# A change to a kernel

A Trainium2 kernel in raw Bass. Each change is traced through the code before it is run; then its result is given, and at the end why.

## The inputs

From the reference program:

~~~python
D_MODEL = 1024
BATCH = 1
SEQ = 512
DEPTH = 2
N_EVEN = (DEPTH + 1) // 2
N_ODD = DEPTH // 2
RMS_EPS = 1e-6
ROPE_THETA = 10000.0
Q_BLOCK = 128
GRID_W = 64
D_FF = 2816
A_HEADS = 4
A_DH = 64
A_QK = A_HEADS * 2 * A_DH
A_V = A_HEADS * 2 * A_DH
B_HEADS = 8
B_DH = 64
B_W = B_HEADS * B_DH
NA_ROWS = 8
NA_COLS = 16
C_WIDTH = 512
C_BLOCKS = 8
C_BW = C_WIDTH // C_BLOCKS
CONV_W = 4
RG_C = 8.0
D_HEADS = 8
D_NOPE = 64
D_ROPE = 32
D_VDIM = 64
D_Q_RANK = 256
D_KV_RANK = 128
EVEN_IN = 2 * A_QK + A_V + 3 * B_W
EVEN_MIX = A_V + B_W
ODD_IN = 2 * C_WIDTH + D_Q_RANK + D_KV_RANK + D_ROPE
ODD_MIX = C_WIDTH + D_HEADS * D_VDIM
kernel_name = "hybrid_diff_na_rglru_mla_encoder"
~~~

The reference program's inputs, by name, type and shape:

~~~text
x: float32 [1, 512, 1024]
ffn1_norm: float32 [2, 1024]
ffn1_wg: float32 [2, 1024, 2816]
ffn1_wu: float32 [2, 1024, 2816]
ffn1_wd: float32 [2, 2816, 1024]
mix_norm: float32 [2, 1024]
ffn2_norm: float32 [2, 1024]
ffn2_wg: float32 [2, 1024, 2816]
ffn2_wu: float32 [2, 1024, 2816]
ffn2_wd: float32 [2, 2816, 1024]
final_norm: float32 [1024]
ev_w_in: float32 [1, 1024, 3072]
ev_w_out: float32 [1, 1024, 1024]
diff_lam: float32 [1, 4, 64]
diff_subln: float32 [1, 128]
na_rpb: float32 [1, 8, 15, 31]
od_w_in: float32 [1, 1024, 1440]
od_w_out: float32 [1, 1024, 1024]
conv_w: float32 [1, 4, 512]
conv_b: float32 [1, 512]
rg_wa: float32 [1, 2, 8, 64, 64]
rg_ba: float32 [1, 2, 512]
rg_wx: float32 [1, 2, 8, 64, 64]
rg_bx: float32 [1, 2, 512]
rg_lam: float32 [1, 2, 512]
mla_gq: float32 [1, 256]
mla_gkv: float32 [1, 128]
mla_wuq: float32 [1, 256, 768]
mla_wukv: float32 [1, 128, 1024]
~~~

## The kernel

This version passes the check below. Parts that the changes do not touch are left out, as marked.

~~~python
from contextlib import ExitStack
import numpy as np
import concourse.bass as bass
from concourse import mybir
ACT = mybir.ActivationFunctionType
ALU = mybir.AluOpType
AX = mybir.AxisListType.X
F32 = mybir.dt.float32
F32R = mybir.dt.float32r
P = 128
SEQ, D, FF = 512, 1024, 2816
KD = D // P
TT = SEQ // P
NF = FF // P
PAIRS = NF // 2
UNIT = 2048
# ... lines 17 to 29 left out
NS = 3
WARM = 14
RP = PAIRS - NS
HALF = SEQ // 2
S1, S2, S3, S4 = range(4)
A11, A12, A21, A22 = range(4, 8)
B11, B21, B22 = range(4, 7)
STEPS = ((0, A11, B11), (0, A12, B21), (0, S2, S2), (0, S3, S3), (0, S1, S1), (0, S4, B22), (1, A11, B11),
         (0, A22, S4), (1, S2, S2), (1, A12, B21), (1, S1, S1), (1, S3, S3), (1, S4, B22), (1, A22, S4))
N_STEP = len(STEPS)
def build_trunk(nc, xT, units, gains, consts, colvec, lamvec, rpb, ident_d, perm_d, rope_a, rope_d, masks_d, last_gain, out):
    ctx = ExitStack()
    with ctx:
        def sem(name):
            return ctx.enter_context(nc.semaphore(name))
        def sb(name, shape, dt=F32, stack=ctx):
            return stack.enter_context(nc.sbuf_tensor(name, shape, dt))
        x = sb("x", [P, KD, SEQ])
        xg_mem = ExitStack()
        xgh = sb("xgh", [P, KD, SEQ], F32R, xg_mem)
        xgl = sb("xgl", [P, KD, SEQ], F32R, xg_mem)
        xg_mem.close()
        xg32 = sb("xg32", [P, 2 * KD, SEQ])
        raw = sb("raw", [P, 2, UNIT])
        wh = sb("wh", [P, 2, UNIT], F32R)
        wl = sb("wl", [P, 2, UNIT], F32R)
# ... lines 56 to 59 left out
        ones = sb("ones", [P, P])
        ident = sb("ident", [P, P])
        gain = sb("gain", [P, 7 * KD])
# ... lines 63 to 68 stand in the diff
        tmh_mem = sb("tmh", [P, 4 * 4 * HALF + 64], F32R, ffn_mem)
        tml_mem = sb("tml", [P, 4 * 4 * HALF + 64], F32R, ffn_mem)
        tmh, tml = (m[:, 0:16 * HALF].rearrange("p (t k n) -> p t k n", t=4, k=4) for m in (tmh_mem, tml_mem))
# ... lines 72 to 74 left out
        mc = sb("mc", [P, 2, 3, HALF], F32, ffn_mem)
# ... lines 76 to 83 left out
        ws = sb("ws", [P, 4, SEQ], F32, sum_mem)
        sum_mem.close()
        ash = sb("ash", [P, 2, SEQ], F32R, ffn_mem)
        asl = sb("asl", [P, 2, SEQ], F32R, ffn_mem)
# ... lines 88 to 176 left out
        ps = ctx.enter_context(nc.psum_tensor("ps", [P, 8, 512], F32))
        C_EPS, C_NLAM, C_KR = 0, 1, 2
        C_RN = 4
        C_NMX, C_SUM, C_CF = 12, 16, 24
        C_OSQ, C_REC = 88, 104
# ... lines 182 to 185 left out
        V_CW, V_CB, V_BA, V_BX, V_LAM, V_GQ, V_GKV, V_SUB = 0, 16, 20, 28, 36, 44, 46, 47
# ... lines 187 to 194 left out
        raw_in = [sem("raw_in0"), sem("raw_in1")]
        w_hi = sem("w_hi")
        w_lo = sem("w_lo")
        w_hi_part = sem("w_hi_part")
        w_lo_part = sem("w_lo_part")
        w_half = sem("w_half")
        x_new = sem("x_new")
# ... lines 202 to 213 left out
        s_sum = sem("s_sum")
        s_hi = sem("s_hi")
        s_lo = sem("s_lo")
# ... lines 217 to 222 stand in the diff
        y_done = sem("y_done")
        xt_done = sem("xt_done")
        xt_read = sem("xt_read")
# ... lines 226 to 231 left out
        def split_hi(act, c, p=0, n=UNIT):
            act.wait_ge(raw_in[c % 2], 16 * p + 16 * (c // 2 + 1))
            if c >= 2:
                act.wait_ge(w_half, 4 * p + 2 * (c - 1))
            nc.scalar.activation(wh[:, c % 2, 0:n], raw[:, c % 2, 0:n], ACT.Copy).then_inc(w_hi, 1)
        def split_lo(dve, c, p=0, n=UNIT):
            dve.wait_ge(w_hi, 2 * p + c + 1)
            nc.vector.tensor_tensor(wl[:, c % 2, 0:n], raw[:, c % 2, 0:n], wh[:, c % 2, 0:n].bitcast(F32),
                                    ALU.subtract).then_inc(w_lo, 1)
        def strip(buf, q):
            return buf.rearrange("p (m c) -> p m c", m=2)[:, :, q * 256:(q + 1) * 256]
        def start_act(act):
# ... lines 244 to 246 left out
            for q in range(4):
# ... lines 248 to 252 left out
                for b in (2 * q, 2 * q + 1):
                    nc.scalar.activation(xgh[:, b, :], x[:, b, :], ACT.Copy,
                                         scale=gain[:, b:b + 1]).then_inc(xg_hi, 1)
# ... lines 256 to 286 left out
        def split_lo_part(pool, c, q, nth):
# ... lines 288 to 292 left out
            ins = nc.gpsimd.tensor_tensor(wl[:, c % 2, quarter(q)], raw[:, c % 2, quarter(q)],
# ... lines 294 to 298 left out
        def three(dst, lh, ll, rh, rl, first, last, onto=False):
            nc.tensor.matmul(dst, lh, rh, start=first, stop=False, skip_group_check=onto)
            nc.tensor.matmul(dst, lh, rl, start=False, stop=False, skip_group_check=onto)
            return nc.tensor.matmul(dst, ll, rh, start=False, stop=last, skip_group_check=onto)
        def block_T(pe, dst, c, m, width=P, step=256, nt=KD, m_step=P):
# ... lines 304 to 309 left out
        def block_T2(pe, dsts, c, wait_x, step=256, m_step=P):
            s = c % 2
            for k in range(KD):
                if wait_x == 0 and k % 2 == 0:
                    if k < KD - 2:
                        pe.wait_ge(w_lo_part, k // 2 + 1)
                    else:
                        pe.wait_ge(w_lo, 1)
                if wait_x is not None:
                    pe.wait_ge(xg_lo, wait_x + k + 1)
                for m in range(2):
                    o = k * step + m * m_step
                    mm = three(dsts[m], wh[:, s, o:o + P], wl[:, s, o:o + P],
                               xgh[:, k, :], xgl[:, k, :], k == 0, k == KD - 1)
                    if k == KD - 1:
# ... lines 325 to 332 stand in the diff
                    dve.wait_ge(y_done, 7 * (n - 1) + b + 1)
                else:
# ... lines 335 to 341 stand in the diff
                    lo_x(dve, n, b)
        def lo_x(dve, n, b):
# ... lines 344 to 351 stand in the diff
                    act.wait_ge(x_new, 8 * (n - 1) + b + 1)
                else:
                    act.wait_ge(x_in[b // 2], 16)
                if n < 6 and b < held:
                    if b >= 6 and last_unit is not None:
                        act.wait_ge(w_half, 2 * (last_unit + 1))
                    nc.scalar.activation(xgh[:, b, :], x[:, b, :], ACT.Copy,
                                         scale=gain[:, n * KD + b:n * KD + b + 1]).then_inc(xg_hi, 1)
                if b == 0 and n:
                    act.wait_ge(ssum_done, n)
                if b == 1 and n:
                    act.wait_ge(sq_sum, 7 * n)
                if b >= 3:
                    act.wait_ge(sq_sum, 7 * n + b - 2)
                dst = acc[:, :] if b == 0 else sqt[:, b % 2, :]
                nc.scalar.activation(dst, x[:, b, :], ACT.Square).then_inc(sq_done, 1)
            for b in range(held, KD):
                act.wait_ge(w_half, 2 * (last_unit + 1))
                nc.scalar.activation(xgh[:, b, :], x[:, b, :], ACT.Copy,
                                     scale=gain[:, n * KD + b:n * KD + b + 1]).then_inc(xg_hi, 1)
# ... lines 372 to 391 left out
        def ffn_up_pe(pe, f, B, n, p):
# ... lines 393 to 405 left out
            if p:
                pe.wait_ge(a32_done, 22 * f + 2 * p)
            if p < NS - 1:
                for m in range(2):
                    block_T(pe, ps[:, 2 + m, :], c1, m, step=P, m_step=1024).then_inc(w_half, 1)
# ... lines 411 to 414 left out
        def slot(buf, B, j):
            q = j % 7
            half = B % 2 if q < 4 else 1 - B % 2
            return buf[:, half, (q % 4) * 512:(q % 4 + 1) * 512]
        def operand(B, j):
            x_, a, _ = STEPS[j]
            return ws[:, a, :] if a < A11 else raw[:, (B + x_) % 2, (a - A11) * 512:(a - A11 + 1) * 512]
# ... lines 422 to 427 left out
        def right_tiles(i):
            if i:
                return (b21h[:, :, :], b21l[:, :, :]) if i == 1 else (b22h[:, :, :], b22l[:, :, :])
# ... lines 431 to 450 stand in the diff
                pe.wait_ge(s_comb, combs - 4)
            if first and j == 0:
                pe.wait_ge(tg_done, 2 * NS * (f + 1))
            if first and j == 3:
                pe.wait_ge(a32_done, 22 * f + 2 * NS)
            if a == S2:
                pe.wait_ge(s_copy, copies + 1)
            if a == S1:
                pe.wait_ge(s_copy, copies + 2)
            if a == A22:
                pe.wait_ge(s_comb, combs + 2)
            bank = 4 * x_ + {A11: 0, S2: 0, S1: 0, A12: 1, S3: 2, A22: 2, S4: 3}[a]
            lh, ll = slot(wh, B, j), slot(wl, B, j)
# ... lines 464 to 466 left out
            mm.then_inc(*((w_half, 2) if j in (10, 13) else (s_prod, 1)))
# ... lines 468 to 470 left out
        def left_hi(act, f, B, r, j):
            x_, a, _ = STEPS[j]
            first = isinstance(r, int) and r == 0
# ... lines 474 to 476 left out
            elif not first:
                prod_wait(act, f, B, r - 1, j + 7)
# ... lines 479 to 485 stand in the diff
            ins.then_inc(w_hi if a == A22 else s_hi, 1)
        def left_lo(dve, f, B, r, j):
            x_, a, _ = STEPS[j]
            first = isinstance(r, int) and r == 0
            if a == A22:
                dve.wait_ge(w_hi, B + 2 * NS + 2 * r + x_ + 1)
            else:
                dve.wait_ge(s_hi, left_count(f, r, j) - (1 if first and j < 4 else 0))
            ins = nc.vector.tensor_tensor(slot(wl, B, j), operand(B, j), slot(wh, B, j).bitcast(F32), ALU.subtract)
            ins.then_inc(w_lo if a == A22 else s_lo, 1)
        def left_sum(dve, f, B, r, x_, i):
            first = isinstance(r, int) and r == 0
# ... lines 498 to 501 left out
            if i == 0:
                dve.wait_ge(raw_in[c % 2], 16 * r + 16 * (c // 2 + 1))
            if x_:
                dve.wait_ge(s_lo, left_count(f, r, (4, 2, 3, 5)[i]) - (1 if first and i in (1, 2) else 0))
# ... lines 506 to 512 stand in the diff
            prod_wait(act, f, B, r, j)
# ... lines 514 to 520 stand in the diff
            j = ((1, 4, 5, 7), (9, 11, 12, 13))[x_][i]
# ... lines 522 to 528 stand in the diff
                dst = tg[:, m, cols]
            else:
# ... lines 531 to 537 stand in the diff
        def prods_act(act, f, B, r, r_next, c_down=None):
            for j in range(N_STEP):
                if j in (0, 2, 4, 6, 8, 10):
                    copy_act(act, f, B, r, j)
                if j == 10 and r_next is None:
                    split_hi(act, c_down)
                if j == 6:
# ... lines 545 to 551 stand in the diff
                elif r_next is not None:
                    left_hi(act, f, B, r_next, j + 6 - N_STEP)
        def prods_dve(dve, f, B, r, r_next, c_down=None):
            for j in range(N_STEP):
# ... lines 556 to 562 left out
                if 8 <= j < 12 and r_next is not None:
                    left_sum(dve, f, B, r_next, 0, j - 8)
                if j + 5 < N_STEP:
# ... lines 566 to 578 stand in the diff
                else:
                    dve.wait_ge(s_sum, done + 2 * i - 3)
                nc.vector.tensor_tensor(tm32[:, dst], u, v, ALU.subtract).then_inc(s_sum, 1)
        def right_part(i):
# ... lines 583 to 592 stand in the diff
                act.wait_ge(xg_free, f + 1)
# ... lines 594 to 600 stand in the diff
            return (ash[:, k2, :], asl[:, k2, :]) if i % 2 == 0 else (tah[:, k2, :], tal[:, k2, :])
        def a_tile(i, k2, j=0):
            return a32[:, bass.ds(2 * i + 4 * j + k2, 1), :]
        def a_hi_act(act, f, i, j=0):
            for k2 in range(2):
                act.wait_ge(a32_done, 22 * f + 2 * i + 4 * j + k2 + 1)
                if i == 0 and k2 == 0 and isinstance(j, int):
                    act.wait_ge(s_lo, left_count(f, RP - 1, 12))
# ... lines 609 to 625 stand in the diff
                mm.then_inc(w_half, 1)
        def down_last_pe(pe, c, src):
            s = c % 2
            pe.wait_ge(w_lo, c + 1)
            for b in range(KD):
                for k2 in range(2):
                    o = k2 * D + b * P
                    mm = three(ps[:, b, :], wh[:, s, o:o + P], wl[:, s, o:o + P], *src(k2), False, k2 == 1)
                if b < KD - 1:
# ... lines 635 to 640 stand in the diff
            h, b = n // 4, n % 4 * 2
            tile = xg32[:, 0:KD, :].rearrange("p (j a) s -> p j (a s)", j=TT)
            return tile[:, 2 * h:2 * h + 2, b * P:(b + 2) * P]
# ... lines 644 to 649 left out
        def final_turn_pe(pe, n, f):
            h, b = n // 4, n % 4 * 2 + f
            pe.wait_ge(x_new, 8 * 5 + 8 * h + b + 1)
# ... lines 653 to 658 left out
        def final_pe(pe, c, src):
            s = c % 2
            pe.wait_ge(w_lo, c + 1)
# ... lines 662 to 704 left out
        def final_act(act):
            act.wait_ge(ssum_done, 6)
            act.wait_ge(w_half, 2 * U_FFN[3] + 4 * NS)
            act.dma_start(gain_row, last_gain.partition_broadcast(P)).then_inc(gain_in, 16)
            nc.scalar.activation(mc[:, 0, 0, 0:1], ones[:, 0:1], ACT.Sqrt)
            for h in range(2):
                for b in range(KD):
                    act.wait_ge(x_new, 8 * 5 + 8 * h + b + 1)
                    if h == 0 and b == 1:
                        act.wait_ge(sq_sum, 7 * 6)
                    if b >= 3:
                        act.wait_ge(sq_sum, 7 * 6 + 7 * h + b - 2)
                    dst = acc[:, tokens(h)] if b == 0 else sqt[:, b % 2, tokens(h)]
                    nc.scalar.activation(dst, x[:, b, tokens(h)], ACT.Square).then_inc(sq_done, 1)
                    if h and b == 3:
                        act.wait_ge(fnorm, 1)
                        nc.scalar.activation(col(C_OSQ, 2), ps[:, 0, 0:2], ACT.Sqrt, bias=col(C_EPS),
                                             scale=1.0 / D).then_inc(fnorm, 1)
                    if h and b == 4:
                        act.wait_ge(fnorm, 3)
                        final_scale_act(act, 0, 0, D).then_inc(out_a, 1)
                    if h and b >= 6:
                        ins = final_scale_act(act, 1, (b - 6) * SEQ, SEQ)
                        if b == 7:
                            ins.then_inc(out_a, 1)
            act.wait_ge(fnorm, 4)
            nc.scalar.activation(col(C_OSQ + 2, 2), ps[:, 4:6, 0:1].rearrange("p a o -> p (a o)"), ACT.Sqrt,
                                 bias=col(C_EPS), scale=1.0 / D).then_inc(fnorm, 1)
            act.wait_ge(fnorm, 6)
            final_scale_act(act, 3, 0, D).then_inc(out_a, 1)
# ... lines 735 to 738 left out
        def final_dve(dve, last_unit):
            for h in range(2):
                for b in range(KD):
                    if h == 0 or b < KD - 1:
                        dve.wait_ge(y_done, 7 * 6 - 7 + 8 * h + b + 1)
                    else:
                        dve.wait_ge(w_half, 2 * (last_unit + 1))
                    nc.vector.scalar_tensor_tensor(x[:, b, tokens(h)], ps[:, b, tokens(h)], 0.5, x[:, b, tokens(h)],
                                                   ALU.mult, ALU.add).then_inc(x_new, 1)
                    if h and b == 1:
                        dve.wait_ge(gain_in, 32)
                    if h and b:
                        final_read_dve(dve, b - 1)
                    if h and b == 3:
                        dve.wait_ge(fnorm, 2)
                        nc.vector.reciprocal(col(C_REC, 2), col(C_OSQ, 2)).then_inc(fnorm, 1)
            final_read_dve(dve, 7)
            dve.wait_ge(fnorm, 5)
            nc.vector.reciprocal(col(C_REC + 2, 2), col(C_OSQ + 2, 2)).then_inc(fnorm, 1)
            dve.wait_ge(fnorm, 6)
            dve.wait_ge(xt_read, 8)
            nc.vector.tensor_scalar(o_tile(2), o_tile(2), col(C_REC + 2), None, ALU.mult).then_inc(out_v, 1)
        def final_pool(pool):
            for h in range(2):
                for b in range(1, KD if h == 0 else KD - 1):
# ... lines 764 to 766 left out
                    nc.gpsimd.tensor_tensor(acc[:, tokens(h)], acc[:, tokens(h)], sqt[:, b % 2, tokens(h)],
                                            ALU.add).then_inc(sq_sum, 1)
        def ffn_pe(pe, f, B, n, last=False):
            for p in range(NS):
                ffn_up_pe(pe, f, B, n, p)
            prods_pe(pe, f, B, 0)
# ... lines 773 to 788 stand in the diff
                    split_hi(act, B + 2 * p + 1)
                if p == 0:
                    norm_act(act, n, 4)
# ... lines 792 to 808 left out
            with act.Fori(1, RP - 1) as r:
                prods_act(act, f, B, r, r + 1)
            c = B + 2 * PAIRS
# ... lines 812 to 827 stand in the diff
                                               rB[:, :], ALU.mult, ALU.mult).then_inc(xn_done, 1)
            if B:
                split_lo(dve, B + 1)
            norm_dve(dve, n)
            dve.wait_ge(rstd, n + 1)
            for p in range(NS):
                for m in range(2):
                    dve.wait_ge(w_half, 2 * (B + 2 * p) + m + 1)
                    if p:
                        dve.wait_ge(a32_done, 22 * f + 2 * p - 1 + m)
# ... lines 838 to 856 left out
                for m in range(2):
                    dve.wait_ge(w_half, 2 * (B + 2 * p + 1) + m + 1)
                    dve.wait_ge(s2_done, 2 * NS * f + 2 * p + m + 1)
                    nc.vector.tensor_tensor(a32[:, 2 * p + m, :], ps[:, 2 + m, :], sg[:, m, :],
                                            ALU.mult).then_inc(a32_done, 1)
# ... lines 862 to 869 left out
            with dve.Fori(1, RP - 1) as r:
                prods_dve(dve, f, B, r, r + 1)
# ... lines 872 to 887 stand in the diff
                pool.wait_ge(silu_done, 22 * f + m + 1)
                nc.gpsimd.tensor_tensor(sg[:, m % 2, :], sg[:, m % 2, :], rB[:, :], ALU.mult).then_inc(s2_done, 1)
# ... lines 890 to 2292 left out
        def _(dve):
# ... lines 2294 to 2305 left out
def unit_rows(w):
    n, d = w.shape
    return w.reshape(n // 256, 2, P, d).transpose(0, 2, 1, 3).reshape(-1, 2 * d)
def unit_quarters(w):
    return w.reshape(2, 4, P, 2, 512).transpose(0, 3, 2, 1, 4).reshape(-1, UNIT)
def padded(a):
    return np.concatenate([a, np.zeros((a.shape[0], UNIT - a.shape[1]), a.dtype)], axis=1)
# ... lines 2313 to 2321 stand in the diff
    inv = (1.0 / (np.float32(10000.0) ** (np.arange(0, dim, 2, dtype=np.float32) / np.float32(dim)))).astype(np.float32)
    ang = (inv[:, None] * np.arange(SEQ, dtype=np.float32)[None, :]).astype(np.float32)
    reps = 2 * (rows - first) // dim
# ... lines 2325 to 2342 left out
def kernel(**inputs):
# ... lines 2344 to 2347 left out
    parts = []
# ... lines 2349 to 2360 left out
    uq = np.concatenate([uq[:, :, 0:64].reshape(2 * P, 512), uq[:, [1, 3, 0, 2, 5, 7, 4, 6], 64:96].reshape(2 * P, 256)],
                        axis=1)
    uq = uq.reshape(2, P, 768).transpose(1, 0, 2).reshape(P, 1536)
    ukv = i["mla_wukv"][0].reshape(P, 8, 2, 64).transpose(0, 2, 1, 3).reshape(P, 1024)
# ... lines 2365 to 2371 stand in the diff
             i["ffn2_norm"][1], i["final_norm"]]
    taps = np.concatenate([channels(i["conv_w"][0, j]) for j in range(4)], axis=1)
    colvec = np.concatenate([taps, channels(i["conv_b"][0]), channels(i["rg_ba"][0].reshape(-1)),
# ... lines 2375 to 2396 left out
~~~

## The check

Each version is built for the chip and then run in the instruction-level simulator with its race detector on. The run must end, and the outputs must be finite and agree with the reference within bounds. A version can fail by a data race, a semaphore race, a deadlock, NaN or inf, wrong values, a read of memory that it has not written, or a refusal by the build. The simulator fills memory that was never written with NaN and refuses most reads of bytes that still belong to an earlier tile.

## Change 1, to the kernel above

~~~diff
--- before.py
+++ after.py
@@ -63,6 +63,9 @@
         cvec = sb("cvec", [P, 48])
         small = sb("small", [P, 136])
         sb("phase", [P, 16])
+        ring_mem = ExitStack()
+        ring = sb("ring", [P, 8, SEQ], F32R, ring_mem)
+        ring_mem.close()
         ffn_mem = ExitStack()
         a32 = sb("a32", [P, NF, SEQ], F32, ffn_mem)
         sb("tm_phase", [P, 48], F32, ffn_mem)
@@ -217,6 +220,7 @@
         s_prod = sem("s_prod")
         s_copy = sem("s_copy")
         s_comb = sem("s_comb")
+        x_part = sem("x_part")
         a32_done = sem("a32_done")
         a_hi = sem("a_hi")
         a_lo = sem("a_lo")
@@ -325,8 +329,8 @@
                         mm.then_inc(w_half, 1)
                 if wait_x is None and k == KD // 2 - 1:
                     mm.then_inc(xg_free, 1)
-        def finish_dve(dve, n, scale, last_unit, held=KD, split=None):
-            for b in range(KD):
+        def finish_dve(dve, n, scale, last_unit, held=KD, split=None, b0=0):
+            for b in range(b0, KD):
                 if b == KD // 2 and split is not None:
                     split_lo(dve, split)
                 if b < KD - 1:
@@ -335,7 +339,7 @@
                     dve.wait_ge(w_half, 2 * (last_unit + 1))
                 nc.vector.scalar_tensor_tensor(x[:, b, :], ps[:, b, :], scale, x[:, b, :],
                                                ALU.mult, ALU.add).then_inc(x_new, 1)
-                if b >= 1 and n < 6 and b <= held:
+                if b > b0 and n < 6 and b <= held:
                     lo_x(dve, n, b - 1)
             for b in range(held, KD) if held < KD else (KD - 1,):
                 if n < 6:
@@ -344,8 +348,8 @@
             dve.wait_ge(xg_hi, 8 * n + b + 1)
             nc.vector.scalar_tensor_tensor(xgl[:, b, :], x[:, b, :], gain[:, n * KD + b:n * KD + b + 1],
                                            xgh[:, b, :].bitcast(F32), ALU.mult, ALU.subtract).then_inc(xg_lo, 1)
-        def finish_act(act, n, last_unit=None, held=KD, split=None):
-            for b in range(KD):
+        def finish_act(act, n, last_unit=None, held=KD, split=None, blocks=range(KD)):
+            for b in blocks:
                 if b == KD // 2 and split is not None:
                     split_hi(act, split)
                 if n:
@@ -431,20 +435,20 @@
             return tuple(m[:, :, :].rearrange("p k s -> p (k s)")[:, 48:48 + 4 * HALF].rearrange("p (k n) -> p k n", k=4)
                          for m in (xgh, xgl))
         def left_count(f, r, j):
-            return (7 + 12 * RP) * f + 7 + 12 * r + j + 1 - (j >= 7)
+            return (38 + 12 * RP) * f + 7 + 12 * r + j + 1 - (j >= 7)
         def prod_wait(eng, f, B, r, j):
             if j in (10, 13):
                 eng.wait_ge(w_half, 2 * (B + 2 * NS + 2 * r) + (2 if j == 10 else 4))
             else:
-                eng.wait_ge(s_prod, 12 * RP * f + 12 * r + j + 1 - (j > 10))
+                eng.wait_ge(s_prod, (24 + 12 * RP) * f + 12 * r + j + 1 - (j > 10))
         def prod_pe(pe, f, B, r, j):
             x_, a, b = STEPS[j]
             first = isinstance(r, int) and r == 0
-            copies, combs = 6 * RP * f + 6 * r + 3 * x_, 8 * RP * f + 8 * r + 4 * x_
+            copies, combs = (12 + 6 * RP) * f + 6 * r + 3 * x_, (28 + 8 * RP) * f + 8 * r + 4 * x_
             if a == A22:
                 pe.wait_ge(w_lo, B + 2 * NS + 2 * r + x_ + 1)
             elif first and j < 2:
-                pe.wait_ge(s_lo, (7 + 12 * RP) * f + 11)
+                pe.wait_ge(s_lo, (38 + 12 * RP) * f + 11)
             else:
                 pe.wait_ge(s_lo, left_count(f, r, j))
             if a == A11 and not first:
@@ -479,7 +483,7 @@
             else:
                 act.wait_ge(w_half, 2 * (B + 2 * NS - (1 if j < 4 else 0)))
             if a < A11:
-                act.wait_ge(s_sum, (4 + 8 * RP) * f + 4 + 8 * r + 4 * x_ + a + 1)
+                act.wait_ge(s_sum, (24 + 8 * RP) * f + 4 + 8 * r + 4 * x_ + a + 1)
             else:
                 act.wait_ge(raw_in[c % 2], 16 * r + 16 * (c // 2 + 1))
             ins = nc.scalar.activation(slot(wh, B, j), operand(B, j), ACT.Copy)
@@ -506,7 +510,7 @@
             elif not first:
                 dve.wait_ge(s_lo, left_count(f, r - 1, (10, 8, 11, 12)[i]))
             if i in (1, 3):
-                dve.wait_ge(s_sum, (4 + 8 * RP) * f + 4 + 8 * r + 4 * x_ + i)
+                dve.wait_ge(s_sum, (24 + 8 * RP) * f + 4 + 8 * r + 4 * x_ + i)
             nc.vector.tensor_tensor(ws[:, i, :], u, v, op).then_inc(s_sum, 1)
         def copy_act(act, f, B, r, j):
             x_, a, _ = STEPS[j]
@@ -514,7 +518,7 @@
             nc.scalar.activation(mc[:, x_, (A11, S2, S1).index(a), :], ps[:, 4 * x_, 0:HALF],
                                  ACT.Copy).then_inc(s_copy, 1)
         def silu_act(act, f, r, m):
-            act.wait_ge(s_comb, 8 * RP * f + 8 * r + 3 + m)
+            act.wait_ge(s_comb, (28 + 8 * RP) * f + 8 * r + 3 + m)
             act.wait_ge(a32_done, 22 * f + 2 * NS + 2 * r - 1 + m)
             nc.scalar.activation(sg[:, m, :], tg[:, m, :], ACT.Silu).then_inc(silu_done, 1)
         def comb_dve(dve, f, B, r, x_, i):
@@ -522,7 +526,7 @@
             m, cols = ((0, slice(0, HALF)), (1, slice(HALF, SEQ)), (0, slice(HALF, SEQ)), (1, slice(0, HALF)))[i]
             bank, part = ((1, 0), (2, 2), (3, 2), (2, 1))[i]
             prod_wait(dve, f, B, r, j)
-            dve.wait_ge(s_copy, 6 * RP * f + 6 * r + 3 * x_ + (1, 3, 3, 3)[i])
+            dve.wait_ge(s_copy, (12 + 6 * RP) * f + 6 * r + 3 * x_ + (1, 3, 3, 3)[i])
             if x_ == 0:
                 if i == 0:
                     dve.wait_ge(silu_done, 22 * f + 2 * NS + 2 * r)
@@ -531,7 +535,7 @@
                 dst = a32[:, bass.ds(2 * NS + 2 * r + m, 1), cols]
             nc.vector.tensor_tensor(dst, ps[:, 4 * x_ + bank, 0:HALF], mc[:, x_, part, :], ALU.add).then_inc(s_comb, 1)
         def a_dve(dve, f, r, m):
-            dve.wait_ge(s_comb, 8 * RP * f + 8 * r + 7 + m)
+            dve.wait_ge(s_comb, (28 + 8 * RP) * f + 8 * r + 7 + m)
             dve.wait_ge(silu_done, 22 * f + 2 * NS + 2 * r + m + 1)
             a = a32[:, bass.ds(2 * NS + 2 * r + m, 1), :]
             nc.vector.tensor_tensor(a, a, sg[:, m, :], ALU.mult).then_inc(a32_done, 1)
@@ -545,7 +549,9 @@
                     silu_act(act, f, r, 0)
                 if j == 8:
                     silu_act(act, f, r, 1)
-                    if r_next is None:
+                    if r_next is None and f < 3:
+                        two_hi(act, f, c_down, 0)
+                    elif r_next is None:
                         a_hi_act(act, f, 0)
                 if j + 6 < N_STEP:
                     left_hi(act, f, B, r, j + 6)
@@ -566,13 +572,15 @@
                     left_lo(dve, f, B, r, j + 5)
                 elif r_next is not None:
                     left_lo(dve, f, B, r_next, j + 5 - N_STEP)
-                if j == 9 and r_next is None:
+                if j == 9 and r_next is None and f < 3:
+                    two_lo(dve, f, 0)
+                elif j == 9 and r_next is None:
                     a_lo_dve(dve, f, 0)
                 if j == 11 and r_next is None:
                     split_lo(dve, c_down)
         def right_sums(dve, f):
             b = [xn[:, 4 * (i // 2):4 * (i // 2) + 4, HALF * (i % 2):HALF * (i % 2 + 1)] for i in range(4)]
-            done = (4 + 8 * RP) * f
+            done = (24 + 8 * RP) * f
             for i, (dst, u, v) in enumerate(((0, b[1], b[0]), (2, b[3], b[1]), (1, b[3], tm32[:, 0]), (3, b[2], tm32[:, 1]))):
                 if i < 2:
                     dve.wait_ge(xn_done, 8 * f + 4 * (i + 1))
@@ -583,10 +591,10 @@
             rows, cols = ((slice(0, 4), slice(0, HALF)), (slice(4, 8), slice(0, HALF)), (slice(4, 8), slice(HALF, SEQ)))[i]
             return *right_tiles(i), xn[:, rows, cols]
         def sums_hi(act, f, t):
-            act.wait_ge(s_sum, (4 + 8 * RP) * f + (1, 3, 3, 4)[t])
+            act.wait_ge(s_sum, (24 + 8 * RP) * f + (1, 3, 3, 4)[t])
             nc.scalar.activation(tmh[:, t], tm32[:, t], ACT.Copy).then_inc(s_hi, 1)
         def sums_lo(dve, f, t):
-            dve.wait_ge(s_hi, (7 + 12 * RP) * f + t + 1)
+            dve.wait_ge(s_hi, (38 + 12 * RP) * f + t + 1)
             nc.vector.tensor_tensor(tml[:, t], tm32[:, t], tmh[:, t].bitcast(F32), ALU.subtract).then_inc(s_lo, 1)
         def right_hi(act, f, i):
             if i == 0:
@@ -594,7 +602,7 @@
             h, _, x32 = right_part(i)
             nc.scalar.activation(h, x32, ACT.Copy).then_inc(s_hi, 1)
         def right_lo(dve, f, i):
-            dve.wait_ge(s_hi, (7 + 12 * RP) * f + (11, 5, 6)[i])
+            dve.wait_ge(s_hi, (38 + 12 * RP) * f + (11, 5, 6)[i])
             h, l, x32 = right_part(i)
             nc.vector.tensor_tensor(l, x32, h.bitcast(F32), ALU.subtract).then_inc(s_lo, 1)
         def a_part(i, k2):
@@ -609,17 +617,17 @@
                 nc.scalar.activation(a_part(i, k2)[0], a_tile(i, k2, j), ACT.Copy).then_inc(a_hi, 1)
         def a_lo_dve(dve, f, i, j=0):
             for k2 in range(2):
-                dve.wait_ge(a_hi, 22 * f + 2 * i + 4 * j + k2 + 1)
+                dve.wait_ge(a_hi, 26 * f + 2 * i + 4 * j + k2 + 1)
                 h, l = a_part(i, k2)
                 nc.vector.tensor_tensor(l, a_tile(i, k2, j), h.bitcast(F32), ALU.subtract).then_inc(a_lo, 1)
         def down_pe(pe, f, c, i, j=0):
             s = c % 2
             pe.wait_ge(w_lo, 2 * j + c + 1)
-            pe.wait_ge(a_lo, 22 * f + 2 * i + 4 * j + 2)
+            pe.wait_ge(a_lo, 26 * f + 2 * i + 4 * j + 2)
             for k2 in range(2):
                 for b in range(KD):
                     if i == 0 and k2 == 0 and isinstance(j, int) and b in (0, 4):
-                        pe.wait_ge(s_comb, 8 * RP * (f + 1) - (0 if b else 4))
+                        pe.wait_ge(s_comb, ((28 + 8 * RP) * f + 8 * RP) - (0 if b else 4))
                     o = k2 * D + b * P
                     mm = three(ps[:, b, :], wh[:, s, o:o + P], wl[:, s, o:o + P], *a_part(i, k2),
                                i == 0 and isinstance(j, int) and k2 == 0, False)
@@ -635,6 +643,315 @@
                     mm.then_inc(y_done, 1)
                 else:
                     mm.then_inc(w_half, 2)
+        def d_base_sum(f):
+            return (24 + 8 * RP) * f + 4 + 8 * RP
+        def d_base_lo(f):
+            return (38 + 12 * RP) * f + 7 + 12 * RP
+        def d_base_prod(f):
+            return (24 + 12 * RP) * f + 12 * RP
+        def d_base_copy(f):
+            return (12 + 6 * RP) * f + 6 * RP
+        def d_base_comb(f):
+            return (28 + 8 * RP) * f + 8 * RP
+        def two_tile(f, p):
+            return 8 + 2 * p if p < 7 else 8 + 2 * (p - 7)
+        def two_part(p, k2):
+            if p < 7:
+                return (xgh[:, 6 + k2, :], xgl[:, 6 + k2, :]) if p % 2 == 0 else (ash[:, k2, :], asl[:, k2, :])
+            q = (p - 7) % 2 * 2 + k2
+            return ring[:, q, :], ring[:, 4 + q, :]
+        def two_free(c, p):
+            if p < 7:
+                return 2 * c + p - 1
+            return 2 * (c + (6, 7)[(p - 9) // 2]) + 1 + (p - 9) % 2
+        def two_hi(act, f, c, p):
+            for k2 in range(2):
+                if p < 7:
+                    act.wait_ge(a32_done, 22 * f + two_tile(f, p) + k2 + 1)
+                if k2 == 0 and p == 1:
+                    act.wait_ge(s_lo, left_count(f, RP - 1, 12))
+                if k2 == 0 and p >= 2 and p != 7 and p != 8:
+                    act.wait_ge(w_half, two_free(c, p))
+                if k2 == 0 and p == 7:
+                    act.wait_ge(s_lo, d_base_lo(f) + 7)
+                nc.scalar.activation(two_part(p, k2)[0], a32[:, two_tile(f, p) + k2, :], ACT.Copy).then_inc(a_hi, 1)
+        def two_lo(dve, f, p):
+            for k2 in range(2):
+                dve.wait_ge(a_hi, 26 * f + 2 * p + k2 + 1)
+                h, l = two_part(p, k2)
+                nc.vector.tensor_tensor(l, a32[:, two_tile(f, p) + k2, :], h.bitcast(F32), ALU.subtract).then_inc(a_lo, 1)
+        def half_unit_pe(pe, f, c, i, p0, k, b0, first, last):
+            s = (c + i) % 2
+            for p in (p0, p0 + 1):
+                pe.wait_ge(a_lo, 26 * f + 2 * p + 2)
+                for k2 in range(2):
+                    for b in range(4):
+                        o = ((p - p0) * 2 + k2) * 512 + b * P
+                        mm = three(ps[:, b0 + b, :], wh[:, s, o:o + P], wl[:, s, o:o + P], *two_part(p, k2),
+                                   first and p == p0 and k2 == 0, False)
+                mm.then_inc(w_half, 1)
+        def phases_pe(pe, f, c, n):
+            pe.wait_ge(s_comb, d_base_comb(f) - 4)
+            for i in range(3):
+                pe.wait_ge(w_lo, c + i + 1)
+                half_unit_pe(pe, f, c, i, 2 * i, 4, 0, i == 0, False)
+            pe.wait_ge(w_lo, c + 4)
+            pe.wait_ge(a_lo, 26 * f + 14)
+            s = (c + 3) % 2
+            for b in range(KD):
+                if b == 4:
+                    pe.wait_ge(s_comb, d_base_comb(f))
+                for k2 in range(2):
+                    o = k2 * D + b * P
+                    mm = three(ps[:, b, :], wh[:, s, o:o + P], wl[:, s, o:o + P], *two_part(6, k2),
+                               b >= 4 and k2 == 0, b < 4 and k2 == 1)
+                if b < 4:
+                    mm.then_inc(y_done, 1)
+                elif b in (4, 7):
+                    mm.then_inc(w_half, 1)
+            for j in range(N_STEP):
+                d_prod_pe(pe, f, c + 4, 0, n, j)
+            for i, p0 in ((6, 7), (7, 9)):
+                pe.wait_ge(w_lo, c + i + 1)
+                half_unit_pe(pe, f, c, i, p0, 4, 4, False, False)
+            for j in range(N_STEP):
+                d_prod_pe(pe, f, c + 8, 1, n, j)
+            pe.wait_ge(w_lo, c + 11)
+            pe.wait_ge(a_lo, 26 * (f + 1))
+            s = (c + 10) % 2
+            for b in range(4):
+                for k in range(4):
+                    o = k * 512 + b * P
+                    mm = three(ps[:, 4 + b, :], wh[:, s, o:o + P], wl[:, s, o:o + P], *two_part(11 + k // 2, k % 2),
+                               False, k == 3)
+                mm.then_inc(*((y_done, 1) if b < 3 else (w_half, 2)))
+        def d_right_tiles(i):
+            if i:
+                return right_tiles(i)
+            return tuple(m[:, 4:6, :].rearrange("p k s -> p (k s)").rearrange("p (k n) -> p k n", k=4)
+                         for m in (xgh, xgl))
+        def d_right(b, k):
+            if b < B11:
+                return tmh[:, b, k, :], tml[:, b, k, :]
+            h, l = d_right_tiles((B11, B21, B22).index(b))
+            return h[:, k, :], l[:, k, :]
+        def d_quad(i):
+            return a32[:, 4 * (i // 2):4 * (i // 2) + 4, HALF * (i % 2):HALF * (i % 2 + 1)]
+        T_PLACE = (0, 3, 1, 2)
+        def d_quad_hi(act, f, c, i):
+            if i == 0:
+                act.wait_ge(a32_done, 22 * f + 8)
+                act.wait_ge(w_half, 2 * c)
+            nc.scalar.activation(d_right_tiles(i)[0], d_quad((0, 2, 3)[i]), ACT.Copy).then_inc(s_hi, 1)
+        def d_quad_lo(dve, f, i):
+            dve.wait_ge(s_hi, d_base_lo(f) + i + 1)
+            h, l = d_right_tiles(i)
+            nc.vector.tensor_tensor(l, d_quad((0, 2, 3)[i]), h.bitcast(F32), ALU.subtract).then_inc(s_lo, 1)
+        def d_right_sum(dve, f, i):
+            b = [d_quad(q) for q in range(4)]
+            dst, u, v = ((b[0], b[1], b[0]), (b[1], b[3], b[1]), (b[3], b[3], b[0]), (b[2], b[2], b[3]))[i]
+            if i >= 2:
+                dve.wait_ge(s_sum, d_base_sum(f) + 2 * i - 3 + (i == 2))
+            nc.vector.tensor_tensor(dst, u, v, ALU.subtract).then_inc(s_sum, 1)
+        T_ORDER = (0, 2, 1, 3)
+        def d_sums_hi(act, f, i):
+            act.wait_ge(s_sum, d_base_sum(f) + i + 1)
+            t = T_ORDER[i]
+            nc.scalar.activation(tmh[:, t], d_quad(T_PLACE[t]), ACT.Copy).then_inc(s_hi, 1)
+        def d_sums_lo(dve, f, i):
+            dve.wait_ge(s_hi, d_base_lo(f) + 3 + i + 1)
+            t = T_ORDER[i]
+            nc.vector.tensor_tensor(tml[:, t], d_quad(T_PLACE[t]), tmh[:, t].bitcast(F32),
+                                    ALU.subtract).then_inc(s_lo, 1)
+        def d_left_count(f, h, j):
+            return 31 * f + 7 + 12 * h + j + 1 - (j >= 7)
+        def d_comb_count(f, h, x_):
+            return 28 * f + 12 * h + (8 if h else 6) * x_
+        def d_prod_wait(eng, f, S, h, j):
+            if j in (10, 13):
+                eng.wait_ge(w_half, 2 * S + (2 if j == 10 else 4))
+            else:
+                eng.wait_ge(s_prod, d_base_prod(f) + 12 * h + j + 1 - (j > 10))
+        def d_bank(x_, a):
+            bank, half = {A11: (0, 0), S2: (0, 0), S1: (0, 0), A12: (0, 1), S3: (1, 0), A22: (1, 0), S4: (1, 1)}[a]
+            return ps[:, 2 * x_ + bank, half * HALF:(half + 1) * HALF]
+        def d_prod_pe(pe, f, S, h, n, j):
+            x_, a, b = STEPS[j]
+            copies = d_base_copy(f) + 6 * h + 3 * x_
+            if a == A22:
+                pe.wait_ge(w_lo, S + x_ + 1)
+            else:
+                pe.wait_ge(s_lo, d_left_count(f, h, j))
+            if a == A11:
+                if h:
+                    pe.wait_ge(x_new, 8 * n + 4)
+                else:
+                    pe.wait_ge(x_part, 4 * f + 2 * x_ + 2)
+            if a == S2:
+                pe.wait_ge(s_copy, copies + 1)
+            if a == S1:
+                pe.wait_ge(s_copy, copies + 2)
+            if a == A22:
+                pe.wait_ge(s_comb, d_comb_count(f, h, x_) + 4)
+            lh, ll = slot(wh, S, j), slot(wl, S, j)
+            for k in range(4):
+                mm = three(d_bank(x_, a), lh[:, k * P:(k + 1) * P], ll[:, k * P:(k + 1) * P], *d_right(b, k),
+                           k == 0 and a in (A11, A12, S3, S4), k == 3, a in (S2, S1, A22))
+            mm.then_inc(*((w_half, 2) if j in (10, 13) else (s_prod, 1)))
+        def d_left_hi(act, f, S, h, j):
+            x_, a, _ = STEPS[j]
+            c = S + x_
+            if j >= 7:
+                d_prod_wait(act, f, S, h, j - 7)
+            else:
+                act.wait_ge(w_half, 2 * (S - (1 if j < 4 else 0)))
+            if a < A11:
+                act.wait_ge(s_sum, d_base_sum(f) + 4 + 8 * h + 4 * x_ + a + 1)
+            else:
+                act.wait_ge(raw_in[c % 2], 16 * (c // 2 + 1))
+            ins = nc.scalar.activation(slot(wh, S, j), operand(S, j), ACT.Copy)
+            ins.then_inc(w_hi if a == A22 else s_hi, 1)
+        def d_left_lo(dve, f, S, h, j):
+            x_, a, _ = STEPS[j]
+            if a == A22:
+                dve.wait_ge(w_hi, S + x_ + 1)
+            else:
+                dve.wait_ge(s_hi, d_left_count(f, h, j))
+            ins = nc.vector.tensor_tensor(slot(wl, S, j), operand(S, j), slot(wh, S, j).bitcast(F32), ALU.subtract)
+            ins.then_inc(w_lo if a == A22 else s_lo, 1)
+        def d_left_sum(dve, f, S, h, x_, i):
+            c = S + x_
+            q = [raw[:, c % 2, n * 512:(n + 1) * 512] for n in range(4)]
+            u, v, op = ((q[2], q[3], ALU.add), (ws[:, S1, :], q[0], ALU.subtract),
+                        (q[0], q[2], ALU.subtract), (q[1], ws[:, S2, :], ALU.subtract))[i]
+            if i == 0:
+                dve.wait_ge(raw_in[c % 2], 16 * (c // 2 + 1))
+            if x_:
+                dve.wait_ge(s_lo, d_left_count(f, h, (4, 2, 3, 5)[i]))
+            elif h:
+                dve.wait_ge(s_lo, d_left_count(f, 0, (10, 8, 11, 12)[i]))
+            else:
+                dve.wait_ge(w_half, 2 * (S - 1))
+            if i in (1, 3):
+                dve.wait_ge(s_sum, d_base_sum(f) + 4 + 8 * h + 4 * x_ + i)
+            nc.vector.tensor_tensor(ws[:, i, :], u, v, op).then_inc(s_sum, 1)
+        def d_copy_act(act, f, S, h, j):
+            x_, a, _ = STEPS[j]
+            d_prod_wait(act, f, S, h, j)
+            nc.scalar.activation(mc[:, x_, (A11, S2, S1).index(a), :], d_bank(x_, A11), ACT.Copy,
+                                 scale=0.5).then_inc(s_copy, 1)
+        def d_comb_dve(dve, f, S, h, x_, i):
+            j = ((1, 4, 5, 7), (9, 11, 12, 13))[x_][i]
+            m, cols = ((0, slice(0, HALF)), (1, slice(HALF, SEQ)), (0, slice(HALF, SEQ)), (1, slice(0, HALF)))[i]
+            a, part = ((A12, 0), (S3, 2), (S4, 2), (A22, 1))[i]
+            b = 4 * h + 2 * x_ + m
+            done = d_comb_count(f, h, x_) + (2 * i if h or i < 3 else 5)
+            if h == 0:
+                dve.wait_ge(x_part, 4 * f + b + 1)
+            dve.wait_ge(s_copy, d_base_copy(f) + 6 * h + 3 * x_ + (1, 3, 3, 3)[i])
+            nc.vector.tensor_tensor(x[:, b, cols], x[:, b, cols], mc[:, x_, part, :], ALU.add).then_inc(s_comb, 1)
+            d_prod_wait(dve, f, S, h, j)
+            dve.wait_ge(s_comb, done + 1)
+            ins = nc.vector.scalar_tensor_tensor(x[:, b, cols], d_bank(x_, a), 0.5, x[:, b, cols], ALU.mult, ALU.add)
+            ins.then_inc(s_comb if h or i < 2 else x_new, 1)
+        def phases_act(act, f, c, n):
+            two_hi(act, f, c, 1)
+            split_hi(act, c + 1)
+            for i in range(3):
+                d_quad_hi(act, f, c, i)
+            two_hi(act, f, c, 2)
+            for i in range(2):
+                d_sums_hi(act, f, i)
+            two_hi(act, f, c, 3)
+            split_hi(act, c + 2)
+            for i in range(2, 4):
+                d_sums_hi(act, f, i)
+            two_hi(act, f, c, 4)
+            two_hi(act, f, c, 5)
+            split_hi(act, c + 3)
+            two_hi(act, f, c, 6)
+            for j in range(6):
+                d_left_hi(act, f, c + 4, 0, j)
+            d_pair_act(act, f, c, 0, c + 4, c + 6, 7)
+            two_hi(act, f, c, 8)
+            split_hi(act, c + 7)
+            two_hi(act, f, c, 9)
+            finish_act(act, n + 1, blocks=range(0, 2))
+            two_hi(act, f, c, 10)
+            finish_act(act, n + 1, blocks=range(2, 4))
+            for j in range(6):
+                d_left_hi(act, f, c + 8, 1, j)
+            d_pair_act(act, f, c, 1, c + 8, c + 10, 11)
+            two_hi(act, f, c, 12)
+            finish_act(act, n + 1, blocks=range(4, KD))
+        def d_pair_act(act, f, c, h, S, c_next, p_next):
+            for j in range(N_STEP):
+                if j in (0, 2, 4, 6, 8, 10):
+                    d_copy_act(act, f, S, h, j)
+                if j == 8:
+                    two_hi(act, f, c, p_next)
+                if j == 10:
+                    split_hi(act, c_next)
+                if j + 6 < N_STEP:
+                    d_left_hi(act, f, S, h, j + 6)
+        def phases_dve(dve, f, c, n):
+            two_lo(dve, f, 1)
+            split_lo(dve, c + 1)
+            for i in range(3):
+                d_quad_lo(dve, f, i)
+            for i in range(2):
+                d_right_sum(dve, f, i)
+            two_lo(dve, f, 2)
+            for i in range(2, 4):
+                d_right_sum(dve, f, i)
+            two_lo(dve, f, 3)
+            split_lo(dve, c + 2)
+            two_lo(dve, f, 4)
+            for i in range(4):
+                d_sums_lo(dve, f, i)
+            two_lo(dve, f, 5)
+            split_lo(dve, c + 3)
+            two_lo(dve, f, 6)
+            for i in range(4):
+                d_left_sum(dve, f, c + 4, 0, 0, i)
+            for j in range(3):
+                d_left_lo(dve, f, c + 4, 0, j)
+            for b in range(4):
+                dve.wait_ge(y_done, 7 * n + b + 1)
+                nc.vector.scalar_tensor_tensor(x[:, b, :], ps[:, b, :], 0.5, x[:, b, :],
+                                               ALU.mult, ALU.add).then_inc(x_part, 1)
+            for j in range(3, 5):
+                d_left_lo(dve, f, c + 4, 0, j)
+            d_pair_dve(dve, f, 0, c + 4, c + 6, 7)
+            two_lo(dve, f, 8)
+            split_lo(dve, c + 7)
+            two_lo(dve, f, 9)
+            lo_x(dve, n + 1, 0)
+            lo_x(dve, n + 1, 1)
+            two_lo(dve, f, 10)
+            for i in range(4):
+                d_left_sum(dve, f, c + 8, 1, 0, i)
+            lo_x(dve, n + 1, 2)
+            lo_x(dve, n + 1, 3)
+            for j in range(5):
+                d_left_lo(dve, f, c + 8, 1, j)
+            d_pair_dve(dve, f, 1, c + 8, c + 10, 11)
+            two_lo(dve, f, 12)
+            dve.wait_ge(s_comb, d_base_comb(f) + 28)
+            finish_dve(dve, n + 1, 0.5, c + PAIRS - 1, b0=4)
+        def d_pair_dve(dve, f, h, S, c_next, p_next):
+            for j in range(N_STEP):
+                i = {1: (0, 0), 4: (0, 1), 5: (0, 2), 7: (0, 3), 9: (1, 0), 11: (1, 1), 12: (1, 2), 13: (1, 3)}.get(j)
+                if i is not None:
+                    d_comb_dve(dve, f, S, h, *i)
+                if j < 4:
+                    d_left_sum(dve, f, S, h, 1, j)
+                if j + 5 < N_STEP:
+                    d_left_lo(dve, f, S, h, j + 5)
+                if j == 9:
+                    two_lo(dve, f, p_next)
+                if j == 11:
+                    split_lo(dve, c_next)
         def o_tile(j):
             return xg32[:, 2 * j:2 * j + 2, :].rearrange("p a s -> p (a s)")
         def o_pair(n):
@@ -773,16 +1090,16 @@
             with pe.Fori(1, RP) as r:
                 prods_pe(pe, f, B, r)
             c = B + 2 * PAIRS
+            if not last:
+                phases_pe(pe, f, c, n)
+                return
             down_pe(pe, f, c, 0)
             with pe.Fori(0, (PAIRS - 3) // 2) as j:
                 for t in (1, 2):
                     down_pe(pe, f, c + t, t, j)
             down_pe(pe, f, c + 9, 9)
-            pe.wait_ge(a_lo, 22 * (f + 1))
-            if last:
-                final_pe(pe, c + 10, lambda k2: a_part(10, k2))
-            else:
-                down_last_pe(pe, c + 10, lambda k2: a_part(10, k2))
+            pe.wait_ge(a_lo, 26 * f + 22)
+            final_pe(pe, c + 10, lambda k2: a_part(10, k2))
         def ffn_act(act, f, B, n, last):
             for p in range(NS):
                 if B or p:
@@ -812,16 +1129,14 @@
             prods_act(act, f, B, RP - 1, None, c)
             if f == 0:
                 setup_act(act)
+            if not last:
+                phases_act(act, f, c, n)
+                return
             with act.Fori(0, (PAIRS - 1) // 2) as j:
                 for t in (1, 2):
                     split_hi(act, c + t, j)
                     a_hi_act(act, f, t, j)
-            if not last:
-                split_hi(act, c + PAIRS)
-            if last:
-                final_act(act)
-            else:
-                finish_act(act, n + 1)
+            final_act(act)
         def ffn_dve(dve, f, B, n, last):
             def normed(k):
                 nc.vector.scalar_tensor_tensor(xn[:, k, :], x[:, k, :], gain[:, n * KD + k:n * KD + k + 1],
@@ -872,16 +1187,14 @@
             prods_dve(dve, f, B, RP - 1, None, c)
             if f == 0:
                 setup_dve(dve)
+            if not last:
+                phases_dve(dve, f, c, n)
+                return
             with dve.Fori(0, (PAIRS - 1) // 2) as j:
                 for t in (1, 2):
                     split_lo(dve, c + t, j)
                     a_lo_dve(dve, f, t, j)
-            if not last:
-                split_lo(dve, c + PAIRS)
-            if last:
-                final_dve(dve, c + PAIRS - 1)
-            else:
-                finish_dve(dve, n + 1, 0.5, c + PAIRS - 1)
+            final_dve(dve, c + PAIRS - 1)
         def ffn_pool(pool, f, B, n):
             pool.wait_ge(rstd, n + 1)
             for m in range(2 * NS):
@@ -2313,9 +2626,16 @@
 def unit_quadrants(w):
     k, n = w.shape
     return w.reshape(KD, P, n // 256, 2, P).transpose(2, 1, 3, 0, 4).reshape(-1, UNIT)
-def ffn_units(wg, wu, wd):
+def unit_four(w):
+    return w.reshape(4, P, 512).transpose(1, 0, 2).reshape(P, UNIT)
+def down_units(wd):
+    quads = unit_quadrants(wd[0:1024])
+    four = [[unit_four(wd[t * P:(t + 4) * P, q * 512:(q + 1) * 512]) for t in (8, 12, 16)] for q in range(2)]
+    return np.concatenate(four[0] + [unit_rows(wd[20 * P:22 * P]), quads[0:2 * P], four[1][0], four[1][1],
+                                     quads[2 * P:4 * P], four[1][2]])
+def ffn_units(wg, wu, wd, last=False):
     g, u = (unit_quadrants(w).reshape(PAIRS, 1, P, UNIT) for w in (wg, wu))
-    return [np.concatenate([g, u], axis=1).reshape(-1, UNIT), unit_rows(wd)]
+    return [np.concatenate([g, u], axis=1).reshape(-1, UNIT), unit_rows(wd) if last else down_units(wd)]
 def channels(v):
     return v.reshape(-1, P).T
 def rope_rows(dim, rows, first):
@@ -2365,7 +2685,7 @@
     wo = np.concatenate([i["od_w_out"][0][512:1024], i["od_w_out"][0][0:512]])
     parts += [unit_cols(od[:, 0:512]), unit_cols(od[:, 1024:1280]), unit_cols(ckv_kr), gates.reshape(P, UNIT),
               unit_cols(od[:, 512:1024]), padded(ukv), padded(uq), unit_rows(wo)]
-    parts += ffn_units(i["ffn2_wg"][1], i["ffn2_wu"][1], i["ffn2_wd"][1])
+    parts += ffn_units(i["ffn2_wg"][1], i["ffn2_wu"][1], i["ffn2_wd"][1], True)
     units = np.concatenate(parts)
     assert units.shape == (N_UNITS * P, UNIT)
     norms = [i["ffn1_norm"][0], i["mix_norm"][0], i["ffn2_norm"][0], i["ffn1_norm"][1], i["mix_norm"][1],
~~~

### Trace

1. The diff, in order.
- `ring` [P, 8, SEQ] F32R is placed in a closed stack, so `a32` lies over it. `x_part` is a new semaphore.
- `finish_dve`/`finish_act` gain `b0`/`blocks`.
- Per-FFN strides change: s_hi/s_lo 7+12RP to 38+12RP, s_prod 12RP to 24+12RP, s_copy 6RP to 12+6RP, s_comb 8RP to 28+8RP, s_sum 4+8RP to 24+8RP, a_hi/a_lo 22f to 26f.
- `prods_act`/`prods_dve` call `two_hi`/`two_lo` for f < 3.
- The new `phases_*` block covers the down projection: `two_*`, `half_unit_pe`, `d_*` helpers. It touches xgh/xgl, ash/asl, tmh/tml, b21/b22, wh/wl, raw, ws, mc, x and PSUM banks 0-7.
- `ffn_pe`/`ffn_act`/`ffn_dve` return early when not last. On the host, `down_units` replaces `unit_rows` for those FFNs.

2. Strides, with RP = 11 - 3 = 8. s_hi/s_lo additions per FFN are 3 quads + 4 sums + 2 × 12 lefts = 31, and 7 + 31 = 38. s_sum adds 4 + 16 = 20, giving 24. s_prod adds 2 × 12 = 24, s_copy 2 × 6 = 12. For s_comb, h=0 gives 4 adds + 2 per x_ = 6, twice = 12; h=1 gives 8 + 8 = 16; the total is 28. a_hi has p = 0..12, so 26. All strides agree.

3. Bases at f=0: `d_base_lo` = 7 + 96 = 103. The last old left of the loop, r=7, j=12, has `left_count` = 7 + 84 + 12 + 1 - 1 = 103. That matches. `d_base_comb` = 64, `d_base_prod` = 96, `d_base_copy` = 48, `d_base_sum` = 68.

4. Does the ring clobber live a32? `ring` is 8 × 2 KiB per partition. If it starts where `a32` starts, it covers tiles 0-7, the quadrants of `d_quad`. It is first written by `two_hi` p=7, which waits `s_lo, d_base_lo(f) + 7`. That is after the three quad lows and four sum lows, the last readers. Closed by that wait.

5. Are ash/asl and ws safe? Odd p below 7 uses ash/asl, and p=5 is the last of these. Units c, c+1, c+2 raise w_half to 2c+6. `d_left_sum` for h=0, x_=0 does `dve.wait_ge(w_half, 2 * (S - 1))` = 2c+6 with S = c+4, so ws is written after p=5 was consumed. Closed.

6. `d_right_sum`: sum 2 writes b3 from new b0 and b3 and waits s_sum base + 2. Sum 3 reads the new b3 and waits base + 3. The quads were converted by ACT before: `d_quad_lo` i=2 waits s_hi 103 + 3 = 106 on the same DVE queue. `tmh` is rewritten after `w_half, 2 * c`, the end of the last pair. Closed.

7. Early progress on p: `two_hi` p=2 waits w_half 2c+1, met by pair 0; p=6 waits 2c+5, met by pair 4. `split_hi(c+2)` waits 2(c+1), met by unit c, which does not need that unit. `split_hi(c+3)` waits 2c+4, met by unit c+1. No cycle up to the first d_left.

8. Now the lefts of pair h=0, S = c+4. ACT writes `nc.scalar.activation(slot(wh, S, j), ...)` and increments s_hi. DVE then has, in `d_left_lo`, `dve.wait_ge(s_hi, d_left_count(f, h, j))`, and reads `slot(wh, S, j).bitcast(F32)`. The count is `31 * f + 7 + 12 * h + j + 1 - (j >= 7)`.
For f=0, h=0, j=0 this is 8. Before this pair s_hi stands at 103 + 7 = 110, so the first left's increment makes it 111. The correct wait would be 111; the line asks for 8. Could a base be added elsewhere? `d_left_lo`, `d_left_sum` and `d_prod_pe` use the result bare, while `d_quad_lo` and `d_sums_lo` add `d_base_lo(f)` on the same semaphore. For f=1 it is 38 against a base of 134 + 103 = 237, no better. Every wait through `d_left_count` is therefore already satisfied.

9. Does something else order ACT's `d_left_hi` j=0 before DVE's `d_left_lo` j=0? DVE's preceding instructions are `two_lo` p=6, which waits a_hi 14, and four `d_left_sum`, which wait raw_in, w_half 2c+6, s_sum. ACT issues `d_left_hi` after `two_hi` p=6, so the a_hi increment precedes the left and does not cover it. raw_in comes from a DMA, w_half from PE, s_sum from DVE itself. Nothing carries the completion of the wh write to DVE. It is unordered on every schedule, a write and read of the same SBUF slot.

10. The same for PE. `d_prod_pe` j=0 waits `s_lo, d_left_count` = 8. It also waits `x_part` 2, raised by DVE after left lows 0..2 were issued in order. That wait covers left lows 0..2, but not ACT's writes of `wh`, which DVE itself has not waited for. Steps such as j=4 are issued by DVE only after the x_part updates, so for them nothing at all holds PE back from `slot(wl, S, 4)`.

11. DVE's write for j=4 goes to slot q=4, in half 1 - S % 2, where unit c+3 sits in wl. ACT's `d_left_hi` j=4 waits 2S = 2c+8 for PE to finish that unit. DVE relied on s_hi for that order, and its y_done waits cover only b < 4, while PE still reads wl for b 4..7. A second race follows from the same line.

12. `d_comb_count` is `28 * f + 12 * h + ...`, also without its base of 64 at f=0. `pe.wait_ge(s_comb, d_comb_count(f, h, x_) + 4)` asks for 4 with s_comb at 64. A22 accumulates into the bank half that S3 wrote, and the comb read of S3 on DVE must come first, so PE and DVE meet in one PSUM bank unordered. `dve.wait_ge(s_comb, done + 1)` is vacuous as well, so the second update of `x[:, b, cols]` follows the first with no completion wait.

13. Remaining places. `d_prod_wait`, the s_copy waits and the s_sum waits do carry their bases: 96, 48, 68. Vacuous waits cannot stall, so no deadlock arises from them. Host units for f < 3: 3 + 1 + 2 + 2 + 2 + 1 = 11 units, as many as `unit_rows` gave. No new operand breaks an engine rule: matmuls write PSUM, and ACT and DVE write SBUF.

14. Weighing: the pieces of the down phase before the left operands close. The first fault met is the DVE read of wh in `d_left_lo` j=0, unordered after ACT's write because `d_left_count` lacks `d_base_lo(f)`; it holds on every schedule. The PE reads of wl and the PSUM bank meeting through `d_comb_count` follow. Wrong values might result too, but the race detector meets the unordered accesses first. Forecast: a data race in the first FFN's down phase.

Verdict before the run: it fails with a data race (chance of passing: 3 in 100).

### Result

The version failed with a data race.

~~~text
RaceCondition: Single-core race (core 0)
READ(wh) without proper synchronization with prior op WRITE(wh) which is Activation instruction #248, but this READ is only synchronized with Activation instructions through #247.
Prior Instruction I-9761 : ACT Activation wait:S[raw_in0]>=224 out=[dt.float32r@wh_set:[[4096, 128], [1, 512]]] in=[dt.float32@raw_set:[[4096, 128], [1, 512]], 0, 1, 0] func=ActivationFunctionType.Copy  update:S[s_hi]++1
Current Instruction I-12988 : DVE TensorTensor wait:S[s_hi]>=8 out=[dt.float32r@wl_set:[[4096, 128], [1, 512]]] in=[dt.float32@raw_set:[[4096, 128], [1, 512]], dt.float32@wh_set:[[4096, 128], [1, 512]]] op=AluOpType.subtract  update:S[s_lo]++1
~~~

## Trying a fix

Steps 8, 9 and 12. DVE's `S[s_hi]>=8` is `d_left_count` without `d_base_lo(f)`; ACT's write #248 needs 111. `d_comb_count` lacks `d_base_comb(f)`. Separate slips mended: unit `c + PAIRS` is never split, and A12's and S4's starts clear written-bits that S2 and A22 need.

~~~diff
--- before.py
+++ after.py
@@ -765,7 +765,7 @@
                                     ALU.subtract).then_inc(s_lo, 1)
         def d_left_count(f, h, j):
-            return 31 * f + 7 + 12 * h + j + 1 - (j >= 7)
+            return d_base_lo(f) + 7 + 12 * h + j + 1 - (j >= 7)
         def d_comb_count(f, h, x_):
-            return 28 * f + 12 * h + (8 if h else 6) * x_
+            return d_base_comb(f) + 12 * h + (8 if h else 6) * x_
         def d_prod_wait(eng, f, S, h, j):
             if j in (10, 13):
@@ -774,5 +774,5 @@
                 eng.wait_ge(s_prod, d_base_prod(f) + 12 * h + j + 1 - (j > 10))
         def d_bank(x_, a):
-            bank, half = {A11: (0, 0), S2: (0, 0), S1: (0, 0), A12: (0, 1), S3: (1, 0), A22: (1, 0), S4: (1, 1)}[a]
+            bank, half = {A11: (0, 0), S2: (0, 0), S1: (0, 0), A12: (1, 1), S3: (1, 0), A22: (1, 0), S4: (0, 1)}[a]
             return ps[:, 2 * x_ + bank, half * HALF:(half + 1) * HALF]
         def d_prod_pe(pe, f, S, h, n, j):
@@ -794,4 +794,8 @@
             if a == A22:
                 pe.wait_ge(s_comb, d_comb_count(f, h, x_) + 4)
+            if a == S3:
+                pe.wait_ge(s_comb, d_comb_count(f, h, x_) + 2)
+            if a == S4:
+                pe.wait_ge(s_copy, copies + 3)
             lh, ll = slot(wh, S, j), slot(wl, S, j)
             for k in range(4):
@@ -884,4 +888,5 @@
             d_pair_act(act, f, c, 1, c + 8, c + 10, 11)
             two_hi(act, f, c, 12)
+            split_hi(act, c + PAIRS)
             finish_act(act, n + 1, blocks=range(4, KD))
         def d_pair_act(act, f, c, h, S, c_next, p_next):
@@ -938,4 +943,5 @@
             d_pair_dve(dve, f, 1, c + 8, c + 10, 11)
             two_lo(dve, f, 12)
+            split_lo(dve, c + PAIRS)
             dve.wait_ge(s_comb, d_base_comb(f) + 28)
             finish_dve(dve, n + 1, 0.5, c + PAIRS - 1, b0=4)
~~~

With both bases the first left waits for 111 and combs count from 64. Swapping A12 and S4 keeps each running sum's bits; the S3 and S4 waits keep PE off banks being read, and combs and copies never need the product they hold back. The restored splits feed the next stage. Left-out overlays of `acc`, `sqt` or `b21h`, and the left-out loader, may still hide a fault, so passing is likely but not sure. Chance of passing: 66 in 100.

The patched version passed the check.

The run confirms the patched version as a whole, which was not run on a chip. The base in `d_left_count` cures the reported race; the base in `d_comb_count` mends the `s_comb` waits of step 12. The split lines and the bank swap with its waits were not tested alone; "never split" is likely, since left-out lines could hold a split. S3 now waits for A12's comb and S4 for S1's copy, because each pair shares a bank. The start passed to `three` in `d_prod_pe` was another place to keep the bits (not run).

## Why change 1 failed

A wait on a running count must include everything counted before it. The code itself holds the rule: `d_quad_lo` and `d_sums_lo` add `d_base_lo(f)`. Before the change, `left_count` carried the per-FFN stride and so ordered the left operands.

The hazard exists on a chip too: the Trainium skill's architecture page says engines synchronize only through semaphores and that unsynced concurrent access to one memory is a real hazard.

The trace in hindsight. The forecast was right. Steps 8 and 9 decided it.

Step 8: "For f=1 it is 38" is false; 31 + 7 + 1 = 39.

Step 10: "nothing at all holds PE back" says too much; j=4 is S1, so PE waits `s_copy, copies + 2`, though that orders ACT, not DVE.

Step 11 is false for j=4: its slot is columns 0 to 511, while b 4..7 read 512 to 1023 and 1536 to 2047. The doubt belongs to j=5 (not run).

Step 12's `s_comb` fault is real in the code, though no run showed it; the patched version adds the base. The step missed that A12's start clears the bits A11's half needs, and S4's start those of S3.

Step 13 missed that the removed `split_hi(act, c + PAIRS)` and `split_lo` are not put back in `phases_act` and `phases_dve`; the patched version puts them there.

To carry over. When a change adds waits on semaphores that run through the whole kernel, evaluate each new count helper at its first use and compare it with the value the semaphore already holds. A helper that omits the base its neighbours add can give a wait that is met before its producer runs.
